# A change to a kernel

A Trainium2 kernel in Tile for eight cores. Each change is traced through the code before it is run; then its result is given, and at the end why.

## The inputs

From the reference program:

~~~python
D_MODEL = 1024
BATCH = 1
SEQ = 1024
DEPTH = 2
N_MIXERS = 2
N_ATTN_LAYERS = (DEPTH + 1) // 2
N_MLSTM_LAYERS = DEPTH // 2
ATTN_HEADS = 16
ATTN_HEAD_DIM = D_MODEL // ATTN_HEADS
DILATION_PATTERNS = ((128, 1), (512, 4), (2048, 16))
N_GROUPS = len(DILATION_PATTERNS)
ATTN_GROUP_WIDTH = ATTN_HEADS * ATTN_HEAD_DIM
ATTN_IN_WIDTH = 3 * N_GROUPS * ATTN_GROUP_WIDTH
REL_BUCKETS = 32
REL_MAX_DISTANCE = 2048
MLSTM_HEADS = 4
MLSTM_V_DIM = D_MODEL // MLSTM_HEADS
MLSTM_QK_DIM = MLSTM_V_DIM // 2
MLSTM_CHUNK = 64
CONV_WIDTH = 4
MLSTM_QK_WIDTH = 2 * MLSTM_HEADS * MLSTM_QK_DIM
MLSTM_VW = MLSTM_HEADS * MLSTM_V_DIM
MLSTM_IN_WIDTH = MLSTM_QK_WIDTH + MLSTM_VW + D_MODEL + 2 * MLSTM_HEADS
D_FF = 4 * D_MODEL
EPS = 1e-6
kernel_name = "hybrid_dilated_attn_mlstm_trunk"
_drawn_inputs = setup_float32
def setup_float32(seed: int = 0) -> dict:
    key = jax.random.key(0)
    ks = jax.random.split(key, 20)
    f32 = jnp.float32
    res_scale = (2.0 * DEPTH) ** -0.5
    nrm = lambda k, shape, sc: jax.random.normal(k, shape, f32) * sc
    f_bias = jnp.linspace(3.0, 6.0, MLSTM_HEADS, dtype=f32)
    gate_bias = jnp.concatenate([
        nrm(ks[9], (N_MLSTM_LAYERS, MLSTM_HEADS), 0.1),
        f_bias[None] + nrm(ks[10], (N_MLSTM_LAYERS, MLSTM_HEADS), 0.1)], axis=-1)
    return {
        "x": nrm(ks[0], (BATCH, SEQ, D_MODEL), 1.0),
        "mixer_norm": 1.0 + nrm(ks[1], (DEPTH, D_MODEL), 0.02),
        "mlp_norm": 1.0 + nrm(ks[2], (DEPTH, D_MODEL), 0.02),
        "rel_bias": nrm(ks[3], (REL_BUCKETS, N_GROUPS, ATTN_HEADS), 0.5),
        "attn_w_in": nrm(ks[4], (N_ATTN_LAYERS, D_MODEL, ATTN_IN_WIDTH), D_MODEL ** -0.5),
        "attn_q_gain": 1.0 + nrm(ks[5], (N_ATTN_LAYERS, N_GROUPS, ATTN_HEAD_DIM), 0.02),
        "attn_k_gain": 1.0 + nrm(ks[6], (N_ATTN_LAYERS, N_GROUPS, ATTN_HEAD_DIM), 0.02),
        "attn_w_out": nrm(ks[7], (N_ATTN_LAYERS, ATTN_GROUP_WIDTH, D_MODEL), ATTN_GROUP_WIDTH ** -0.5 * res_scale),
        "mlstm_w_in": nrm(ks[8], (N_MLSTM_LAYERS, D_MODEL, MLSTM_IN_WIDTH), D_MODEL ** -0.5),
        "mlstm_gate_bias": gate_bias,
        "mlstm_conv_w": nrm(ks[11], (N_MLSTM_LAYERS, CONV_WIDTH, MLSTM_QK_WIDTH), CONV_WIDTH ** -0.5),
        "mlstm_conv_b": nrm(ks[12], (N_MLSTM_LAYERS, MLSTM_QK_WIDTH), 0.02),
        "mlstm_out_gain": 1.0 + nrm(ks[13], (N_MLSTM_LAYERS, MLSTM_HEADS, MLSTM_V_DIM), 0.02),
        "mlstm_w_out": nrm(ks[14], (N_MLSTM_LAYERS, MLSTM_VW, D_MODEL), MLSTM_VW ** -0.5 * res_scale),
        "mlp_w_in": nrm(ks[15], (DEPTH, D_MODEL, D_FF), D_MODEL ** -0.5),
        "mlp_w_out": nrm(ks[16], (DEPTH, D_FF, D_MODEL), D_FF ** -0.5 * res_scale),
    }
def setup_float32(seed=0):
    import zlib
    import numpy as np
    out = dict(_drawn_inputs(seed))
    spreads = {}
    factors = {'mixer_norm': 7.587,
     'mlp_norm': 3.364,
     'attn_q_gain': 8.0,
     'attn_k_gain': 8.0,
     'mlstm_conv_b': 200.0,
     'mlstm_out_gain': 186.36}
    for name, (base, spread) in spreads.items():
        noise = np.random.default_rng([zlib.crc32(name.encode()), seed]).standard_normal(out[name].shape)
        drawn = base * np.exp(spread * noise) if base else spread * noise
        out[name] = __import__('jax').numpy.asarray(drawn.astype(out[name].dtype))
    for name, factor in factors.items():
        out[name] = (out[name] * factor).astype(out[name].dtype)
    return out
def setup_inputs():
    return {k: jnp.asarray(v).astype(jnp.bfloat16) for k, v in setup_float32(0).items()}
~~~

## The kernel

This version passes the check below. Parts that the changes do not touch are left out, as marked.

~~~python
import math
import numpy as np
import ml_dtypes
import concourse.bass as bass
from concourse import mybir
F16 = mybir.dt.float16
BF16 = mybir.dt.bfloat16
F32 = mybir.dt.float32
ACT = mybir.ActivationFunctionType
ALU = mybir.AluOpType
X = mybir.AxisListType.X
GROUPS = [list(range(8))]
NEG = -1.0e30
EPS = 1e-6
PATTERNS = ((128, 1), (512, 4), (2048, 16))
NRING, NLATE, GATE = 10, 3, 27
DIL = (1, 4, 8)
def input_shard_spec():
    return {"rel_bias": (None, None, ("core_a", "core_b", "hbm"))}
def _bucket(dist):
    d = np.maximum(dist.astype(np.float32), np.float32(1.0))
    large = 16 + (np.log(d / np.float32(16)) / np.float32(math.log(2048 / 16)) * np.float32(16)).astype(np.int32)
    large = np.minimum(large, 31)
    return np.where(dist < 16, dist, large)
# ... lines 25 to 44 left out
    for g, (_, dil) in enumerate(PATTERNS):
# ... lines 46 to 69 left out
class K:
    def __init__(self, tc, ins, outs):
        self.tc, self.nc, self.ins, self.out = tc, tc.nc, ins, outs[0]
    def ps(self, shape=(128, 512), dt=F32, name="ps"):
        return self.psum.tile(list(shape), dt, name=name, tag="b")
    def wchunk(self, src):
# ... lines 76 to 81 left out
        t = pool.tile([128, 4096], BF16, name="wch", tag="wch")
# ... lines 83 to 88 left out
    def spdma(self, **kw):
        return self.tc.keep_in_program_order(self.nc.sync.dma_start(**kw))
    def gate(self, src, tag):
        gd = self.nc.dram_tensor("gate_d" + tag, list(src.shape), src.dtype)
        self.spdma(out=gd[:, :], in_=src)
    def plan_ring(self):
        i = self.ins
        kp = lambda m: m.rearrange("(k p) n -> p k n", p=128)
        wo0 = i["attn_w_out"][0].rearrange("(R h i j) n -> h R i (j n)", R=8, h=2, i=16)
        wm, wo1 = i["mlstm_w_in"][0], i["mlstm_w_out"][0]
        w1 = lambda l: [kp(i["mlp_w_in"][l, :, c * 512:(c + 1) * 512]) for c in range(8)]
        w2r = [kp(i["mlp_w_out"][0, c * 512:(c + 1) * 512, :]) for c in range(8)]
        w2c = [kp(i["mlp_w_out"][1, c * 1024:(c + 1) * 1024, n * 512:(n + 1) * 512]) for n in range(2) for c in range(4)]
        self.ring = [wo0[0], wo0[1]] + w1(0) + w2r + [kp(wm[:, c * 512:(c + 1) * 512]) for c in (1, 2, 3, 0, 4, 5)] + \
                    [kp(wo1[:, c * 512:(c + 1) * 512]) for c in range(2)] + w1(1) + w2c
        self.issued, self.taken, self.gated = [], 0, True
    def issue(self, upto):
        while len(self.issued) < min(upto, len(self.ring)):
            self.issued.append(self.wchunk(self.ring[len(self.issued)]))
    def take(self, a):
        self.issue(min(self.taken + NRING + NLATE, GATE if self.gated else 99))
        t = self.issued[self.taken]
        self.taken += 1
        return t[:].rearrange("p (a b) -> p a b", a=a)
    def groups(self, W):
        return [(0, 3), (3, 3), (6, 2)] if W > 128 else [(0, 4), (4, 2), (6, 2)]
    def accs(self, W, name):
        return [self.ps((128, n, W), F32, name) for _, n in self.groups(W)]
    def residual(self, g, acc, scale, xres, xnew):
        m0, n = g
        self.nc.vector.scalar_tensor_tensor(out=xnew[:, m0:m0 + n, :], in0=acc[:], scalar=scale, in1=xres[:, m0:m0 + n, :], op0=ALU.mult, op1=ALU.add)
    def norm(self, x, W, gcol, lnb, hT, mask=None):
# ... lines 121 to 123 left out
        for i, (m0, n) in enumerate(gs):
            sq = p.tile([128, 4, W], BF16, name="nsq", tag="nsq", bufs=3)
# ... lines 126 to 128 left out
        ln = p.tile([128, W], F32, name="nln", tag="nln2", bufs=1)
        nc.scalar.activation(out=ln[:], in_=ssp[:], func=ACT.Ln, scale=1.0 / 1024, bias=self.eps[:, 0:1])
        rs = p.tile([128, W], F32, name="nrs", tag="nrs2", bufs=1)
# ... lines 132 to 136 left out
    def mlp_up(self, hT, W):
        nc, p = self.nc, self.mp
        hid = p.tile([128, 32 * 131], F16, name="hid", tag="hid", bufs=1)[:, 0:32 * W].rearrange("p (a b) -> p a b", a=32)
        for c in range(8):
# ... lines 141 to 151 left out
            for e in range(2):
                r = p.tile([128, 2, W], F16, name="mrelu", tag="mrelu", bufs=4)
# ... lines 154 to 159 left out
        gs, ac = self.groups(W), self.accs(W, "m2")
# ... lines 161 to 170 left out
    def mlp1(self, hT, xres):
        tc, nc, p = self.tc, self.nc, self.mp
        x3t = p.tile([128, 1024], F32, name="x3t", tag="go", bufs=1)
# ... lines 174 to 182 left out
        with tc.collective(replica_groups=GROUPS, shared_outs=[flat[:, 0:8192].bitcast(BF16)], sems=4) as cc:
            for n in range(2):
                ws = [self.take(8) for _ in range(4)]
                def mm(c, e):
                    for k in range(8):
                        nc.tensor.matmul(acs[2 * n + e][:], hid[:, c * 8 + k, :], ws[c][:, k, e * 256:e * 256 + 256], start=(c == 0 and k == 0), stop=(c == 3 and k == 7))
# ... lines 189 to 192 left out
                for e in range(2):
# ... lines 194 to 196 left out
                    xo = p.tile([128, 256], BF16, name="xo", tag="xo", bufs=4)
# ... lines 198 to 202 left out
    def attention(self):
        tc, nc, ins, ap = self.tc, self.nc, self.ins, self.ap
        pid = self.pid
        C = self.C
        x = ins["x"]
        qk = {}
        va = [ap.tile([128, 24, 128], F16, name=f"va{h}") for h in range(2)]
        ball = ap.tile([128, 12, 256], BF16, name="ball")
        for g in range(3):
            for w in range(2):
                for h in range(2):
                    qk[g, w, h] = ap.tile([128, 1024], F16, name=f"qk{g}{w}{h}")
        e2 = ap.tile([128, 8, 128], BF16, name="e2")
        oh = ap.tile([33, 6, 384], BF16, name="oh")
        rb = ap.tile([33, 6], BF16, name="rb")
        bp = tc.sbuf_pool(name="bp", bufs=1, reuse_waits="tile")
        bpool = bp.__enter__()
        wq = bpool.tile([128, 9, 8, 128], BF16, name="wq")
        xT = bpool.tile([128, 8, 1024], F16, name="xT")
# ... lines 222 to 224 left out
        nc.gpsimd.dma_start(out=rb[0:32, :], in_=ins["rel_bias"].rearrange("b g h -> b (g h)"))
        nc.gpsimd.dma_start(out=oh[:].rearrange("p a b -> p (a b)"), in_=C["oh"][:, :])
        self.late_consts()
        xst = [ep.tile([128, 1024], BF16, name=f"xst{i}") for i in range(8)]
        wsrc = ins["attn_w_in"][0].rearrange("(k p) (b c n) -> p b k c n", p=128, b=9, c=8)
        def loadx(i):
            nc.sync.dma_start(out=xst[i][:], in_=x[0, i * 128:(i + 1) * 128, :])
        def loadw(b):
            nc.sync.dma_start(out=wq[:, b, :, :], in_=wsrc[:, b, :, bass.ds(pid, 1), :].rearrange("p k c n -> p k (c n)"))
# ... lines 234 to 241 left out
        D = {}
        def sumsq(i):
            sa = ep.tile([128, 1], F32, name="xsa", tag="xsa", bufs=4)
            sb = ep.tile([128, 1], F32, name="xsb", tag="xsb", bufs=4)
            nc.scalar.activation(out=va[0][:, 0:4, :], in_=xst[i][:, 0:512].rearrange("p (a b) -> p a b", a=4), func=ACT.Square, accum_out=sa[:])
            nc.vector.tensor_tensor_reduce(out=va[1][:, 0:4, :].rearrange("p a b -> p (a b)"), in0=xst[i][:, 512:1024], in1=xst[i][:, 512:1024],
                                           scale=1.0 / 1024, scalar=EPS, op0=ALU.mult, op1=ALU.add, accum_out=sb[:])
            return sa, sb
        def diag(i, ss):
            ln = ep.tile([128, 1], F32, name="nln", tag="nln", bufs=4)
            rs = ep.tile([128, 1], F32, name="nrs", tag="nrs", bufs=4)
            nc.scalar.activation(out=ln[:], in_=ss[0][:], func=ACT.Ln, scale=1.0 / 1024, bias=ss[1][:, 0:1])
            nc.scalar.activation(out=rs[:], in_=ln[:], func=ACT.Exp, scale=-0.5)
            D[i] = ep.tile([128, 128], F16, name="xD", tag="xD", bufs=8)
            nc.vector.tensor_scalar(out=D[i][:], in0=self.id16[:], scalar1=rs[:, 0:1], scalar2=None, op0=ALU.mult)
        def evict(k, half, t):
            o, g = xT[:, k, half * 512:(half + 1) * 512], self.vecT[:, k:k + 1]
            if k % 2 == 0:
                nc.scalar.activation(out=o, in_=t[:], func=ACT.Copy, scale=g)
            else:
                nc.vector.tensor_scalar(out=o, in0=t[:], scalar1=g, scalar2=None, op0=ALU.mult)
        def xtrans(t, k, i):
            nc.tensor.matmul(t[:, (i % 4) * 128:(i % 4 + 1) * 128], xst[i][:, k * 128:(k + 1) * 128], D[i][:], start=True, stop=True)
        with tc.manual_schedule(engines={nc.vector.engine, nc.scalar.engine}):
            for i in range(4):
                diag(i, sumsq(i))
# ... lines 268 to 272 left out
            for k in range(7):
                xtrans(tiles[k], k, 3)
            tiles.append(self.ps(name="xtp"))
            for i in range(4):
                xtrans(tiles[7], 7, i)
            for k in range(8):
                evict(k, 0, tiles[k])
        for i in range(4, 8):
            diag(i, sumsq(i))
        for g in range(3):
            for w in range(2):
                for h in range(2):
                    t = qk[g, w, h]
                    lo, aug = (64, 64) if h == 0 else (0, 0)
                    nc.gpsimd.memset(t[lo:lo + 64, :], 0.0)
                    if w == 1:
                        nc.gpsimd.memset(t[aug:aug + 1, :], 1.0)
        nc.gpsimd.memset(va[0][:, :, 64:128], 1.0)
        nc.gpsimd.memset(va[1][:, :, 0:64], 1.0)
        def perm(apx, g):
            return apx if g == 0 else apx.rearrange("p (i r) -> p r i", r=DIL[g])
        def dst(t, rows, g, half):
            if g == 0:
                return t[rows, half * 512:(half + 1) * 512]
            return t[rows, :].rearrange("p (r h i) -> p r h i", r=DIL[g], h=2)[:, :, half, :]
        sqp = tc.sbuf_pool(name="sqp", bufs=1, reuse_waits="tile")
        e1p = sqp.__enter__()
        pend = []
        def finish():
            if not pend:
                return
            g, w, half, acc, sq = pend.pop()
            sp = self.ps(name="ssps")
            nc.tensor.matmul(sp[:], self.blk16[:], sq[:], start=True, stop=True)
            rs = e1p.tile([128, 512], F32, name="qrs", tag="qrs", bufs=2)
            nc.scalar.activation(out=rs[:], in_=sp[:], func=ACT.Ln, scale=256.0 / 64, bias=self.eps[:, 0:1])
            nc.scalar.activation(out=rs[:], in_=rs[:], func=ACT.Exp, scale=-0.5)
            for h in range(2):
                r = slice(h * 64, h * 64 + 64)
                nc.vector.scalar_tensor_tensor(
                    out=dst(qk[g, w, h], r, g, half), in0=perm(acc[r, :], g), scalar=self.qkg[r, w * 3 + g:w * 3 + g + 1],
                    in1=perm(rs[r, :], g), op0=ALU.mult, op1=ALU.mult)
        def unit(g, w, half):
            acc = self.ps(name="qkps")
            for k in range(8):
                nc.tensor.matmul(acc[:], wq[:, w * 3 + g, k, :], xT[:, k, half * 512:(half + 1) * 512], start=(k == 0), stop=(k == 7))
            sq = e1p.tile([128, 512], F16, name="sq", tag="sq", bufs=2)
            nc.scalar.activation(out=sq[:], in_=acc[:], func=ACT.Square, scale=1.0 / 16)
            finish()
            pend.append((g, w, half, acc, sq))
        def vtok(g, b, k):
            if g == 0:
                return xT[:, k, b * 128:(b + 1) * 128]
            if g == 1:
                r, n = b // 2, b % 2
                return xT[:, k, :].rearrange("p (i r) -> p r i", r=4)[:, r, n * 128:(n + 1) * 128]
            return xT[:, k, :].rearrange("p (i r) -> p r i", r=8)[:, b, :]
        def vunit(g, b4):
            acc = self.ps((128, 4, 128), F32, "vps")
            for bb in range(4):
                for k in range(8):
                    nc.tensor.matmul(acc[:, bb, :], vtok(g, b4 * 4 + bb, k), wq[:, 6 + g, k, :], start=(k == 0), stop=(k == 7))
            o = g * 8 + b4 * 4
            nc.vector.tensor_copy(out=va[0][:, o:o + 4, 0:64], in_=acc[:, :, 0:64])
            nc.scalar.copy(out=va[1][:, o:o + 4, 64:128], in_=acc[:, :, 64:128])
        m2s = {}
        def spass(g):
            m2 = ap.tile([128, 2, 8, 2], F32, name="m2", tag="m2", bufs=3)
            nc.gpsimd.memset(m2[:], NEG)
            m2s[g] = m2
            for h in range(2):
                q, kk = qk[g, 0, h], qk[g, 1, h]
                bS = ball[:, (g * 2 + h) * 2 + 1, :]
                if g < 2:
                    for u in range(4):
                        sp = self.ps((128, 4, 128), F32, "sps")
                        first = (u == 0) if g == 0 else True
                        for e in range(2):
                            b = u * 2 + e
                            qs = q[:, b * 128:(b + 1) * 128]
                            if first and e == 0:
                                o = sp[:, 1, :]
                                nc.tensor.matmul(o, self.idf[:], bS[:, 128:256], start=True, stop=False)
                                nc.tensor.matmul(o, qs, kk[:, b * 128:(b + 1) * 128], start=False, stop=True)
                            else:
                                o = sp[:, 2 * e:2 * e + 2, :].rearrange("p a b -> p (a b)")
                                nc.tensor.matmul(o, self.idf[:], bS, start=True, stop=False)
                                nc.tensor.matmul(o, qs, kk[:, (b - 1) * 128:(b + 1) * 128], start=False, stop=True)
                        s0 = 1 if first else 0
                        nc.vector.tensor_reduce(out=m2[:, h, u * 2:u * 2 + 2, :].rearrange("p a b -> p (a b)")[:, s0:4], in_=sp[:, s0:4, :], axis=X, op=ALU.max)
                else:
                    for u in range(2):
                        sp = self.ps((128, 4, 128), F32, "sps")
                        for e in range(4):
                            b = u * 4 + e
                            nc.tensor.matmul(sp[:, e, :], self.idf[:], bS[:, 128:256], start=True, stop=False)
                            nc.tensor.matmul(sp[:, e, :], q[:, b * 128:(b + 1) * 128], kk[:, b * 128:(b + 1) * 128], start=False, stop=True)
                        nc.vector.tensor_reduce(out=m2[:, h, u * 4:u * 4 + 4, 0], in_=sp[:], axis=X, op=ALU.max)
        mT = {}
        def mtrans(g):
            mx = ap.tile([128, 128], BF16, name="mx", tag="mx", bufs=3)
            nc.gpsimd.memset(mx[:], 0.0)
            m2 = m2s[g]
            nc.vector.tensor_tensor(out=mx[:, 0:16].rearrange("p (h b) -> p h b", h=2), in0=m2[:, :, :, 0], in1=m2[:, :, :, 1], op=ALU.max)
            tp = self.ps((128, 128), BF16, "mtp")
            nc.tensor.transpose(tp[:], mx[:], self.idb[:])
            mT[g] = ap.tile([128, 128], BF16, name="mt", tag="mt", bufs=3)
            nc.vector.tensor_copy(out=mT[g][:], in_=tp[:])
        def xhalf1(ks):
            for k in ks:
                t = self.ps(name="xtp1")
                for i in range(4, 8):
                    xtrans(t, k, i)
                evict(k, 1, t)
        def jmax():
            negM = e1p.tile([128, 1024], F16, name="negM")
            for half in range(2):
                bc = self.negb[half]
                a0 = e1p.tile([128, 512], F32, name="ma", tag="qrs", bufs=2)
                nc.scalar.copy(out=a0[:], in_=bc[0][:])
                a1 = e1p.tile([128, 512], F32, name="mb", tag="qrs", bufs=2)
                v4 = lambda t: t.rearrange("p (r i) -> p r i", r=4)
                w4 = lambda t: t.rearrange("p (i r) -> p r i", r=4)
                v8 = lambda t: t.rearrange("p (r i) -> p r i", r=8)
                w8 = lambda t: t.rearrange("p (i r) -> p r i", r=8)
                nc.vector.tensor_tensor(out=w4(a1[:]), in0=v4(bc[1][:]), in1=w4(a0[:]), op=ALU.min)
                nc.vector.tensor_tensor(out=w8(negM[:, half * 512:(half + 1) * 512]), in0=v8(bc[2][:]), in1=w8(a1[:]), op=ALU.min)
            for h in range(2):
                for g in (2, 1, 0):
                    row = 64 if h == 0 else 0
                    s = negM[row:row + 1, :]
                    d = qk[g, 0, h][row:row + 1, :]
                    if g > 0:
                        s = s.rearrange("p (i r) -> p r i", r=DIL[g])
                        d = d.rearrange("p (r i) -> p r i", r=DIL[g])
                    eng = (nc.gpsimd.tensor_copy, nc.scalar.copy, nc.vector.tensor_copy)[g]
                    eng(out=d, in_=s)
        unit(0, 0, 0)
        unit(0, 1, 0)
        unit(1, 0, 0)
        xhalf1((0, 1, 2))
        unit(1, 1, 0)
        xhalf1((3, 4, 5))
        unit(2, 0, 0)
        xhalf1((6, 7))
        bd = nc.dram_tensor("bias_d", [6, 6 * 384], BF16)
        tsb = ep.tile([6, 6 * 384], BF16, name="tsb")
        ohf = oh[:].rearrange("p a b -> p (a b)")
        for c in range(5):
            lo, hi = c * 512, min(c * 512 + 512, 2304)
            t = self.ps((6, 512), F32, "bps")
            nc.tensor.matmul(t[:, 0:hi - lo], rb[:], ohf[:, lo:hi], start=True, stop=True)
            (nc.scalar.copy if c % 2 else nc.vector.tensor_copy)(out=tsb[:, lo:hi], in_=t[:, 0:hi - lo])
        nc.gpsimd.dma_start(out=bd[:, :], in_=tsb[:])
        bv = ball[:].rearrange("p (g h v) c -> g v p h c", g=3, h=2)
        for g in range(3):
            for rev in range(2):
                off = (g * 2) * 2304 + (rev * 3 + g) * 384 + (128 if rev == 0 else 127)
                nc.gpsimd.dma_start(out=bv[g, rev], in_=bass.AP(bd, off - 127, [[1, 128], [2304, 2], [1, 256]]))
        nc.gpsimd.dma_start(out=e2[:].rearrange("p a b -> p (a b)"), in_=C["e2"][:, :])
        self.gate(ball[0:1, 11, 0:64], "0")
        self.issue(NRING)
        unit(2, 1, 0)
        unit(0, 0, 1)
        unit(0, 1, 1)
        unit(1, 0, 1)
        unit(1, 1, 1)
        spass(0)
        self.make_vec()
        unit(2, 0, 1)
        unit(2, 1, 1)
        mtrans(0)
        spass(1)
        finish()
        spass(2)
        vunit(0, 0)
        vunit(0, 1)
        mtrans(1)
        vunit(1, 0)
        mtrans(2)
        vunit(1, 1)
        self.negb = self.maxcast(mT, e2)
        jmax()
        vunit(2, 0)
        vunit(2, 1)
        sqp.__exit__(None, None, None)
        e0.__exit__(None, None, None)
        bp.__exit__(None, None, None)
        self.wp2cm = tc.sbuf_pool(name="wp2", bufs=NLATE, side="right", reuse_waits="tile")
        self.wp2 = self.wp2cm.__enter__()
        cp = tc.sbuf_pool(name="cp", bufs=1, reuse_waits="tile")
        cpool = cp.__enter__()
        xown = cpool.tile([128, 1024], BF16, name="xown")
        xh = cpool.tile([128, 1024], BF16, name="xh")
        nc.gpsimd.memset(xh[:], 0.0)
        self.spdma(out=xown[:], in_=x[0, bass.ds(pid * 128, 128), :])
        self.spdma(out=xh[0:3, :], in_=x[0, bass.ds((pid * 128 + 1021) % 1024, 3), :])
        self.issue(NRING + NLATE)
        yw = cpool.tile([128, 8, 131], F16, name="yw")
        yd = nc.dram_tensor("y_d", [2, 8, 64, 131], F16)
        fin0 = None
        ycm = tc.collective(replica_groups=GROUPS, shared_outs=[self.yall[0][:], self.yall[1][:]], sems=2)
        ycc = ycm.__enter__()
        def yfinish(h, pv):
            nr = slice(0, 64) if h == 0 else slice(64, 128)
            dr = slice(64, 128) if h == 0 else slice(0, 64)
            for half in range(2):
                rec = cpool.tile([128, 512], F32, name="rec", tag="rec", bufs=2)
# ... lines 481 to 494 left out
        def xwindow():
            th = self.ps((128, 8, 4), BF16, "x0h")
            for k in range(8):
                nc.tensor.matmul(th[:, k, 0:3], xh[:, k * 128:(k + 1) * 128], self.idb[:, 0:3], is_transpose=True, start=True, stop=True)
            nc.vector.tensor_copy(out=self.x0T[:, :, 0:3], in_=th[:, :, 0:3])
            t = self.ps((128, 8, 128), BF16, "x0p")
            for k in range(8):
                nc.tensor.transpose(t[:, k, :], xown[:, k * 128:(k + 1) * 128], self.idb[:])
            nc.vector.tensor_copy(out=self.x0T[:, :, 3:131], in_=t[:])
        for h in range(2):
            pv = [self.ps(name="pv") for _ in range(2)]
            started = [False, False]
            def mm(bank, o, lhsT, rhs):
                nc.tensor.matmul(o, lhsT, rhs, start=not started[bank], stop=False, skip_group_check=True)
                started[bank] = True
# ... lines 510 to 517 left out
            def pvs():
                g, un, pos, pt = queue.pop(0)
                for (kb, qb, nq), o0 in zip(un, pos):
                    vv = va[h][:, g * 8 + kb, :]
                    if g == 0:
                        for e in range(nq):
                            b = qb + e
                            mm(b // 4, pv[b // 4][:, (b % 4) * 128:(b % 4 + 1) * 128], vv, pt[:, o0 + e * 128:o0 + (e + 1) * 128])
                    elif g == 1:
                        r, n0 = qb // 2, qb % 2
                        for e in range(nq):
                            mm(n0 + e, pv[n0 + e][:].rearrange("p (i r) -> p r i", r=4)[:, r, :], vv, pt[:, o0 + e * 128:o0 + (e + 1) * 128])
                    else:
                        for half in range(2):
                            mm(half, pv[half][:].rearrange("p (i r) -> p r i", r=8)[:, qb, :], vv, pt[:, o0 + half * 64:o0 + half * 64 + 64])
            for g, un in units:
                q, kk = qk[g, 0, h], qk[g, 1, h]
                sp = self.ps(name="stps")
                off, pos = 0, []
                for (kb, qb, nq) in un:
                    n = nq * 128
                    o = sp[:, off:off + n]
                    nc.tensor.matmul(o, self.idf[:], ball[:, (g * 2 + h) * 2, 0:n], start=True, stop=False)
                    nc.tensor.matmul(o, kk[:, kb * 128:(kb + 1) * 128], q[:, qb * 128:qb * 128 + n], start=False, stop=True)
                    pos.append(off)
                    off += n
                pt = cpool.tile([128, 512], F16, name="pt", tag="pt", bufs=4)
                nc.scalar.activation(out=pt[:, 0:off], in_=sp[:, 0:off], func=ACT.Exp)
                queue.append((g, un, pos, pt))
                if h == 1 and len(queue) == 3 and fin0 is not None:
                    fin0()
                    fin0 = None
                    xwindow()
                if len(queue) > 2:
# ... lines 552 to 554 left out
            if h == 0:
                fin0 = lambda pv=pv: yfinish(0, pv)
            else:
                yfinish(1, pv)
        ycm.__exit__(None, None, None)
        cp.__exit__(None, None, None)
    def maxcast(self, mT, e2):
        nc = self.nc
        res = []
        for half in range(2):
            bc = []
            for g in range(3):
                t = self.ps(name="mbc")
                for bb in range(4):
                    if g == 0:
                        nc.tensor.matmul(t[:, bb * 128:(bb + 1) * 128], e2[:, half * 4 + bb, :], mT[g][:], start=True, stop=True)
                    elif g == 1:
                        nc.tensor.matmul(t[:, bb * 128:(bb + 1) * 128], e2[:, bb * 2 + half, :], mT[g][:], start=True, stop=True)
                    else:
                        for bx in (2 * bb, 2 * bb + 1):
                            nc.tensor.matmul(t[:, bx * 64:(bx + 1) * 64], e2[:, bx, :], mT[g][:, half * 64:(half + 1) * 64], start=True, stop=True)
                bc.append(t)
            res.append(bc)
        return res
    def make_vec0(self):
        nc = self.nc
        t = self.ps((128, 16), F32, "vecp0")
        nc.tensor.matmul(t[:], self.vec0[:], self.id16[:, 0:16], start=True, stop=True)
        nc.vector.tensor_copy(out=self.vecT[:, 0:8], in_=t[:, 0:8])
        nc.vector.tensor_scalar(out=self.qkg[:, 0:3], in0=t[:, 8:11], scalar1=0.125, scalar2=None, op0=ALU.mult)
        nc.vector.tensor_copy(out=self.qkg[:, 3:6], in_=t[:, 11:14])
    def make_vec(self):
        nc = self.nc
        t = self.ps((128, 128), F32, "vecp")
        nc.tensor.matmul(t[:], self.vec[:], self.id16[:], start=True, stop=True)
        nc.vector.tensor_copy(out=self.vecT[:, 8:80], in_=t[:, 8:80])
        self.cbh = self.pp.tile([128, 8], F32, name="cbh")
        nc.vector.tensor_scalar(out=self.cbh[:], in0=self.vecT[:, 64:72], scalar1=0.5, scalar2=None, op0=ALU.mult)
    def mlstm(self, x2, x3):
        tc, nc, ins, mp, pp = self.tc, self.nc, self.ins, self.mp, self.pp
        C = self.C
        hT = mp.tile([128, 8, 131], F16, name="hT", tag="hT", bufs=1)
        self.norm(x2, 131, 8, self.lnb[:, 0:1], hT, mask=self.cm[:, 16:19])
        qkp = mp.tile([128, 8, 131], F16, name="qkp")
        qks = mp.tile([128, 8, 128], F16, name="qks")
        def qkproj(t0):
            w = self.take(8)
            for t2 in range(2):
                acc = self.ps((128, 2, 131), F32, "qkps2")
                for e in range(2):
                    c = (t2 * 2 + e) * 128
                    for k in range(8):
                        nc.tensor.matmul(acc[:, e, :], w[:, k, c:c + 128], hT[:, k, :], start=(k == 0), stop=(k == 7))
                (nc.scalar.copy if t2 else nc.vector.tensor_copy)(out=qkp[:, t0 + t2 * 2:t0 + t2 * 2 + 2, :], in_=acc[:])
        def conv(t0):
            cps = self.ps((128, 4, 128), F32, "cps")
            for t in range(t0, t0 + 4):
                for j in range(4):
                    nc.tensor.matmul(cps[:, t - t0, :], self.cdiag[:, t, j, :], qkp[:, t, j:j + 128], start=(j == 0), stop=(j == 3))
            self.cps = cps
        def tables(name):
            tc.keep_in_program_order(nc.scalar.preload_act_table_set(name))
# ... lines 617 to 619 left out
        gt = mp.tile([128, 8], F32, name="gt")
        nc.vector.tensor_tensor(out=gt[:], in0=gp[:], in1=self.gb[:], op=ALU.add)
        li, fx = gt[:, 0:4], gt[:, 4:8]
        ab = mp.tile([128, 4], F32, name="gab")
        nc.scalar.activation(out=ab[:], in_=fx, func=ACT.Abs)
        ex = mp.tile([128, 4], F32, name="gex")
        nc.scalar.activation(out=ex[:], in_=ab[:], func=ACT.Exp, scale=-1.0)
        sp = mp.tile([128, 4], F32, name="gsp")
# ... lines 628 to 630 left out
        lf = mp.tile([128, 4], F32, name="glf")
# ... lines 632 to 635 left out
        ABs = mp.tile([128, 8], F32, name="ABs")
        a = mp.tile([128, 4], F32, name="ga")
        nc.vector.tensor_tensor(out=a[:], in0=li, in1=bps[:, 0:4], op=ALU.subtract)
        dg = mp.tile([128, 4, 128], F32, name="gdg")
        for h in range(4):
            nc.vector.tensor_scalar(out=dg[:, h, :], in0=self.id32[:], scalar1=a[:, h:h + 1], scalar2=None, op0=ALU.mult)
        b = mp.tile([128, 4], F32, name="gb8")
        nc.vector.tensor_copy(out=b[:], in_=bps[:, 0:4])
        nc.vector.tensor_copy(out=ABs[:, 4:8], in_=bps[:, 4:8])
        vaug = mp.tile([128, 4, 257], F16, name="vaug")
        nc.gpsimd.memset(vaug[:, :, 256:257], 1.0)
        def vproj(n):
            acc = self.ps((128, 2, 256), F32, "vps2")
            w = self.take(8)
            for k in range(8):
                nc.tensor.matmul(acc[:].rearrange("p a b -> p (a b)"), hT[:, k, 3:131], w[:, k, :], start=(k == 0), stop=(k == 7))
            nc.vector.tensor_copy(out=vaug[:, 2 * n, 0:256], in_=acc[:, 0, :])
            nc.scalar.copy(out=vaug[:, 2 * n + 1, 0:256], in_=acc[:, 1, :])
# ... lines 654 to 665 left out
        ws = mp.tile([128, 4], F32, name="gws")
        nc.vector.tensor_tensor(out=ws[:], in0=a[:], in1=ABs[:, 0:4], op=ALU.subtract)
        wse = mp.tile([128, 4], F32, name="gwse")
# ... lines 669 to 675 left out
        stx = mp.tile([128, 1028], F16, name="stx")
        kw = mp.tile([128, 4, 128], F16, name="kw")
# ... lines 678 to 692 left out
        abc = mp.tile([128, 4, 128], F32, name="gabc")
        nc.scalar.copy(out=abc[:], in_=abp[:])
        qkproj(0)
        gl = mp.tile([128, 4, 128], F32, name="ggl")
        for h in range(4):
            nc.vector.tensor_tensor_scan(out=gl[:, h, :], data0=abc[:, h, :], data1=abc[:, h, :], initial=NEG, op0=ALU.max, op1=ALU.max)
        glt = mp.tile([128, 4], F32, name="gglt")
        jk = dg
        nc.gpsimd.tensor_tensor(out=jk[:], in0=gl[:], in1=self.id32[:].unsqueeze(1).to_broadcast([128, 4, 128]), op=ALU.mult)
        conv(0)
        qth = mp.tile([128, 4, 128], F32, name="qth")
        for t in range(4):
            nc.scalar.activation(out=qth[:, t, :], in_=self.cps[:, t, :], func=ACT.Tanh, bias=self.cbh[:, t:t + 1], scale=0.5)
        E = mp.tile([128, 4, 128], F32, name="gE")
# ... lines 707 to 709 left out
        r1 = mp.tile([8, 9, 4], F32, name="gr1")
        r2 = mp.tile([8, 8, 4], F32, name="gr2")
# ... lines 712 to 721 left out
        go = mp.tile([128, 1024], F32, name="go", tag="go", bufs=1)
        def ogate(n):
            acc = self.ps(name="ops")
            w = self.take(8)
            for k in range(8):
                nc.tensor.matmul(acc[:], hT[:, k, 3:131], w[:, k, :], start=(k == 0), stop=(k == 7))
            nc.scalar.activation(out=go[:, n * 512:(n + 1) * 512], in_=acc[:], func=ACT.Tanh, scale=0.5)
            nc.gpsimd.tensor_scalar(out=go[:, n * 512:(n + 1) * 512], in0=go[:, n * 512:(n + 1) * 512], scalar1=1.0, scalar2=None, op0=ALU.add)
# ... lines 730 to 732 left out
        gam = mp.tile([128, 8, 4], F32, name="ggam")
        nc.vector.tensor_tensor(out=gam[:], in0=abb[:, 0:8, :], in1=cm[:, 8:16].unsqueeze(2).to_broadcast([128, 8, 4]), op=ALU.add)
        P = mp.tile([128, 4], F32, name="gP")
        nc.vector.tensor_reduce(out=P[:], in_=gam[:].rearrange("p r h -> p h r"), axis=X, op=ALU.max)
        nc.vector.tensor_scalar(out=P[:], in0=P[:], scalar1=0.0, scalar2=None, op0=ALU.max)
        wd = mp.tile([128, 8, 4], F32, name="gwd")
        nc.vector.tensor_tensor(out=wd[:], in0=gam[:], in1=P[:].unsqueeze(1).to_broadcast([128, 8, 4]), op=ALU.subtract)
        wr = mp.tile([128, 8, 4], F32, name="gwr")
        nc.scalar.activation(out=wr[:], in_=wd[:], func=ACT.Exp)
        Pp = mp.tile([128, 4], F32, name="gPp")
        nc.vector.tensor_tensor(out=Pp[:], in0=P[:], in1=abb[:, 8, :], op=ALU.add)
        nc.vector.tensor_reduce(out=glt[:], in_=jk[:], axis=X, op=ALU.add)
        G = mp.tile([128, 4], F32, name="gG")
        nc.vector.tensor_tensor(out=G[:], in0=glt[:], in1=Pp[:], op=ALU.max)
        dd = mp.tile([128, 3, 4], F32, name="gdd")
# ... lines 748 to 750 left out
        fe = mp.tile([128, 3, 4], F32, name="gfe")
# ... lines 752 to 754 left out
        W = mp.tile([128, 4, 128], F16, name="Wi")
        for h in range(4):
            nc.tensor.matmul(st[:, h, :], qks[:, 4 + h, :], qks[:, h, :], start=True, stop=True)
        qs = mp.tile([128, 32 * 131], F16, name="qsc", tag="hid", bufs=1)[:, 0:28 * 128].rearrange("p (a b) -> p a b", a=28)
# ... lines 759 to 762 left out
        f2 = mp.tile([128, 4], F32, name="gf2")
# ... lines 764 to 766 left out
        nl = mp.tile([128, 4, 257], F32, name="nl")
# ... lines 768 to 771 left out
        yt = mp.tile([128, 1024], F16, name="ym")
        yT = mp.tile([128, 8, 128], F16, name="yT2")
        nt = mp.tile([128, 4, 257], F32, name="nn")
        ss = mp.tile([128, 4], F32, name="hss")
        dn = mp.tile([128, 4], F32, name="hdn")
# ... lines 777 to 779 left out
        def heads(hb):
            hs = slice(2 * hb, 2 * hb + 2)
            for h in (2 * hb, 2 * hb + 1):
# ... lines 783 to 786 left out
                j = mp.tile([128, 256], BF16, name="hj", tag="hj", bufs=2)
# ... lines 788 to 790 left out
            rd = mp.tile([128, 2], F32, name="rd", tag="rd", bufs=2)
            nc.vector.reciprocal(out=rd[:], in_=dn[:, hs])
            v1 = mp.tile([128, 2], F32, name="v1", tag="v1", bufs=2)
# ... lines 794 to 797 left out
            rr = mp.tile([128, 2], F32, name="rr", tag="rr", bufs=2)
            nc.vector.tensor_tensor(out=rr[:], in0=rd[:], in1=v1[:], op=ALU.mult)
            rrs.append(rr)
        def scale(hb):
            rr = rrs[hb]
            for e in range(2):
                h = 2 * hb + e
                nc.vector.scalar_tensor_tensor(out=yt[:, h * 256:(h + 1) * 256], in0=nt[:, h, 0:256], scalar=rr[:, e:e + 1], in1=go[:, h * 256:(h + 1) * 256], op0=ALU.mult, op1=ALU.mult)
        def ytrans(n):
            t = self.ps((128, 4, 128), F16, "ytp")
            for k in range(4):
                nc.tensor.transpose(t[:, k, :], yt[:, (n * 4 + k) * 128:(n * 4 + k + 1) * 128], self.id16[:])
            nc.vector.tensor_tensor(out=yT[:, n * 4:n * 4 + 4, :], in0=t[:], in1=self.og[:, n * 4:n * 4 + 4].unsqueeze(2).to_broadcast([128, 4, 128]), op=ALU.mult)
        def wo1(js, m):
            for j in js:
                nc.tensor.matmul(wacc[m // 4][:, m % 4, :], wo[m // 4][:, j, m % 4 * 128:(m % 4 + 1) * 128], yT[:, j, :],
                                 start=(j == 0 and m % 4 == 0), stop=(j == 7), skip_group_check=True)
# ... lines 815 to 829 left out
    def build(self):
# ... lines 831 to 834 left out
        with tc.sbuf_pool(name="pp", bufs=1) as pp, tc.sbuf_pool(name="wp", bufs=NRING) as wp, tc.psum_pool(name="psum", bufs=8) as psum:
            self.pp, self.wp, self.psum = pp, wp, psum
            self.plan_ring()
            def const(name, shape, dt, key=None):
                t = pp.tile(shape, dt, name=name)
                nc.gpsimd.dma_start(out=t[:], in_=C[key or name][:, :])
                return t
            self.eps = pp.tile([128, 1], F32, name="eps")
            nc.vector.memset(self.eps[:], EPS)
            self.lnb = pp.tile([128, 2], F32, name="lnb")
            nc.vector.memset(self.lnb[:, 0:1], 0.0)
            nc.vector.memset(self.lnb[:, 1:2], math.log(0.125))
            self.id16 = pp.tile([128, 128], F16, name="id16")
            nc.scalar.dma_start(out=self.id16[:], in_=C["id16"][:, :])
            self.vec0 = pp.tile([128, 128], BF16, name="vec0")
# ... lines 850 to 854 left out
            self.vec = pp.tile([128, 128], BF16, name="vec")
            nc.vector.memset(self.vec[:], 0.0)
            self.vecT = pp.tile([128, 86], F32, name="vecT")
            self.qkg = pp.tile([128, 6], F32, name="qkg")
            def vload(r, src):
                nc.gpsimd.dma_start(out=self.vec[r:r + src.shape[0], 0:src.shape[1]], in_=src)
            def late_consts():
                self.blk16 = const("blk16", [128, 128], F16)
                vload(8, rows(ins["mixer_norm"][1:2, :]))
                vload(16, rows(ins["mlp_norm"][:, :]))
                vload(32, rows(ins["mlstm_conv_w"][0]))
                vload(64, rows(ins["mlstm_conv_b"][:, :]))
                vload(72, rows(ins["mlstm_out_gain"].rearrange("a h v -> a (h v)")))
                self.idb = const("idb", [128, 128], BF16)
                self.idf = const("idf", [128, 128], BF16)
                self.oneb = const("oneb", [128, 128], BF16)
                self.wg = pp.tile([128, 8, 8], BF16, name="wg")
                nc.gpsimd.dma_start(out=self.wg[:], in_=ins["mlstm_w_in"][0, :, 3072:3080].rearrange("(k p) n -> p k n", p=128))
            self.late_consts = late_consts
            self.x0T = pp.tile([128, 8, 131], BF16, name="x0T")
            self.yall = [pp.tile([128, 4 * 131], F16, name=f"yall{h}") for h in range(2)]
# ... lines 876 to 878 left out
            with tc.sbuf_pool(name="mp", bufs=1, reuse_waits="tile") as mp:
# ... lines 880 to 884 left out
                self.cm = mp.tile([128, 20], F32, name="cm")
                nc.sync.dma_start(out=self.cm[:], in_=C["cm"][bass.ds(pid, 1), :, :].rearrange("a b c -> (a b) c"))
                self.dl = mp.tile([8, 16], F32, name="dl")
                nc.gpsimd.dma_start(out=self.dl[:], in_=C["dl"][:, :])
                self.lm = mp.tile([8, 1], F32, name="lm")
                nc.gpsimd.dma_start(out=self.lm[:], in_=C["lm"][bass.ds(pid, 1), :, :].rearrange("a b c -> (a b) c"))
                self.gb = mp.tile([128, 8], BF16, name="gbias")
                nc.gpsimd.dma_start(out=self.gb[:], in_=ins["mlstm_gate_bias"][0:1, :].to_broadcast([128, 8]))
                self.og = mp.tile([128, 8], F32, name="og")
                nc.gpsimd.tensor_scalar(out=self.og[:], in0=self.vecT[:, 72:80], scalar1=0.5, scalar2=None, op0=ALU.mult)
                self.cdiag = mp.tile([128, 8, 4, 128], BF16, name="cdiag")
# ... lines 896 to 898 left out
                x1 = mp.tile([128, 8, 131], F32, name="x1")
                x2 = mp.tile([128, 8, 131], F32, name="x2")
                self.ABr = mp.tile([8, 8], F32, name="ABr")
                self.sall = mp.tile([128, 8, 1028], F16, name="sall")
# ... lines 903 to 915 left out
                hT = mp.tile([128, 8, 131], F16, name="hT", tag="hT", bufs=1)
# ... lines 917 to 923 left out
                hT = mp.tile([128, 8, 128], F16, name="hTf", tag="hTf", bufs=1)
# ... lines 925 to 927 left out
    def mconst(self, name, dt):
        t = self.mp.tile([128, 128], dt, name=name)
        self.nc.gpsimd.dma_start(out=t[:], in_=self.C[name][:, :])
        return t
    def dbg(self, name, t):
        if not DBG:
            return
        W = t.shape[2]
        d = self.nc.dram_tensor(name, [128, 8, W], F32)
        self.nc.gpsimd.dma_start(out=d[:, :, :], in_=t[:])
DBG = True
def kernel(tc, ins, outs):
    K(tc, ins, outs).build()
~~~

## The check

Each version is built for the chip and then run in the instruction-level simulator with its race detector on. The run must end, and the outputs must be finite and agree with the reference within bounds. A version can fail by a data race, a semaphore race, a deadlock, NaN or inf, wrong values, a read of memory that it has not written, or a refusal by the build. The simulator fills memory that was never written with NaN and refuses most reads of bytes that still belong to an earlier tile. Tile gives a tile its slot at its first write; tiles of one tag take their slots in the order in which the code first writes them, while other ready work may be reordered; a deadlock over slots is found when the kernel is built. The race detector takes semaphore waits and drains, with what follows from them, as order. Queue order serves between TensorE's matmuls and transposes, except in the row-tile case below; on another engine it does not order a compute instruction's write after an earlier compute instruction's read, whatever the distance. It also counts as data races, when nothing orders them, two engines on one PSUM bank and 32-partition quadrant, reads included; two matmuls from different row tiles of one tiling mode into one bank and quadrant; and two Pool instructions in which different Q7 cores both read or both write the same 16 partitions, the cores being counted from each operand's start partition. A wait on an engine's compute instruction covers its earlier compute instructions. Most reads of SBUF or PSUM bytes last written under another tensor's name are refused, padding included.

## Change 1, to the kernel above

~~~diff
--- before.py
+++ after.py
@@ -222,9 +222,9 @@
         e0 = tc.sbuf_pool(name="e0", bufs=1, reuse_waits="tile")
         ep = e0.__enter__()
         nc.vector.memset(rb[:], 1.0)
+        self.late_consts()
         nc.gpsimd.dma_start(out=rb[0:32, :], in_=ins["rel_bias"].rearrange("b g h -> b (g h)"))
         nc.gpsimd.dma_start(out=oh[:].rearrange("p a b -> p (a b)"), in_=C["oh"][:, :])
-        self.late_consts()
         xst = [ep.tile([128, 1024], BF16, name=f"xst{i}") for i in range(8)]
         wsrc = ins["attn_w_in"][0].rearrange("(k p) (b c n) -> p b k c n", p=128, b=9, c=8)
         def loadx(i):
@@ -263,8 +263,12 @@
         def xtrans(t, k, i):
             nc.tensor.matmul(t[:, (i % 4) * 128:(i % 4 + 1) * 128], xst[i][:, k * 128:(k + 1) * 128], D[i][:], start=True, stop=True)
         with tc.manual_schedule(engines={nc.vector.engine, nc.scalar.engine}):
-            for i in range(4):
-                diag(i, sumsq(i))
+            ss = {}
+            for i in range(5):
+                if i < 4:
+                    ss[i] = sumsq(i)
+                if i:
+                    diag(i - 1, ss[i - 1])
             tiles = [self.ps(name="xtp") for _ in range(7)]
             for i in range(3):
                 for k in range(7):
@@ -277,8 +281,6 @@
                 xtrans(tiles[7], 7, i)
             for k in range(8):
                 evict(k, 0, tiles[k])
-        for i in range(4, 8):
-            diag(i, sumsq(i))
         for g in range(3):
             for w in range(2):
                 for h in range(2):
@@ -287,8 +289,6 @@
                     nc.gpsimd.memset(t[lo:lo + 64, :], 0.0)
                     if w == 1:
                         nc.gpsimd.memset(t[aug:aug + 1, :], 1.0)
-        nc.gpsimd.memset(va[0][:, :, 64:128], 1.0)
-        nc.gpsimd.memset(va[1][:, :, 0:64], 1.0)
         def perm(apx, g):
             return apx if g == 0 else apx.rearrange("p (i r) -> p r i", r=DIL[g])
         def dst(t, rows, g, half):
@@ -327,53 +327,44 @@
                 r, n = b // 2, b % 2
                 return xT[:, k, :].rearrange("p (i r) -> p r i", r=4)[:, r, n * 128:(n + 1) * 128]
             return xT[:, k, :].rearrange("p (i r) -> p r i", r=8)[:, b, :]
-        def vunit(g, b4):
+        def vgen(g, b4):
             acc = self.ps((128, 4, 128), F32, "vps")
             for bb in range(4):
                 for k in range(8):
                     nc.tensor.matmul(acc[:, bb, :], vtok(g, b4 * 4 + bb, k), wq[:, 6 + g, k, :], start=(k == 0), stop=(k == 7))
+                if bb < 3:
+                    yield
             o = g * 8 + b4 * 4
-            nc.vector.tensor_copy(out=va[0][:, o:o + 4, 0:64], in_=acc[:, :, 0:64])
+            nc.scalar.copy(out=va[0][:, o:o + 4, 0:64], in_=acc[:, :, 0:64])
             nc.scalar.copy(out=va[1][:, o:o + 4, 64:128], in_=acc[:, :, 64:128])
+            yield
         m2s = {}
-        def spass(g):
-            m2 = ap.tile([128, 2, 8, 2], F32, name="m2", tag="m2", bufs=3)
-            nc.gpsimd.memset(m2[:], NEG)
-            m2s[g] = m2
+        def sgen(g):
+            m2 = m2s[g] = ap.tile([128, 16], F32, name="m2", tag="m2", bufs=3)
+            per = 4 if g == 2 else 2
             for h in range(2):
                 q, kk = qk[g, 0, h], qk[g, 1, h]
                 bS = ball[:, (g * 2 + h) * 2 + 1, :]
-                if g < 2:
-                    for u in range(4):
-                        sp = self.ps((128, 4, 128), F32, "sps")
-                        first = (u == 0) if g == 0 else True
-                        for e in range(2):
-                            b = u * 2 + e
-                            qs = q[:, b * 128:(b + 1) * 128]
-                            if first and e == 0:
-                                o = sp[:, 1, :]
-                                nc.tensor.matmul(o, self.idf[:], bS[:, 128:256], start=True, stop=False)
-                                nc.tensor.matmul(o, qs, kk[:, b * 128:(b + 1) * 128], start=False, stop=True)
-                            else:
-                                o = sp[:, 2 * e:2 * e + 2, :].rearrange("p a b -> p (a b)")
-                                nc.tensor.matmul(o, self.idf[:], bS, start=True, stop=False)
-                                nc.tensor.matmul(o, qs, kk[:, (b - 1) * 128:(b + 1) * 128], start=False, stop=True)
-                        s0 = 1 if first else 0
-                        nc.vector.tensor_reduce(out=m2[:, h, u * 2:u * 2 + 2, :].rearrange("p a b -> p (a b)")[:, s0:4], in_=sp[:, s0:4, :], axis=X, op=ALU.max)
-                else:
-                    for u in range(2):
-                        sp = self.ps((128, 4, 128), F32, "sps")
-                        for e in range(4):
-                            b = u * 4 + e
-                            nc.tensor.matmul(sp[:, e, :], self.idf[:], bS[:, 128:256], start=True, stop=False)
-                            nc.tensor.matmul(sp[:, e, :], q[:, b * 128:(b + 1) * 128], kk[:, b * 128:(b + 1) * 128], start=False, stop=True)
-                        nc.vector.tensor_reduce(out=m2[:, h, u * 4:u * 4 + 4, 0], in_=sp[:], axis=X, op=ALU.max)
+                for u in range(8 // per):
+                    sp = self.ps((128, 512), F32, "sps")
+                    todo = []
+                    for e in range(per):
+                        b = u * per + e
+                        n = 1 if g == 2 or (b == 0 if g == 0 else b % 2 == 0) else 2
+                        o = sp[:, e * (512 // per):e * (512 // per) + n * 128]
+                        nc.tensor.matmul(o, q[:, b * 128:(b + 1) * 128], kk[:, (b + 1 - n) * 128:(b + 1) * 128], start=True, stop=True)
+                        todo.append((o, n, b))
+                    for o, n, b in todo:
+                        jk = e1p.tile([128, 256], BF16, name="sjk", tag="sjk", bufs=2)
+                        nc.vector.tensor_tensor_reduce(out=jk[:, 0:n * 128], in0=o, in1=bS[:, 256 - n * 128:256], scale=1.0, scalar=NEG,
+                                                       op0=ALU.add, op1=ALU.max, accum_out=m2[:, h * 8 + b:h * 8 + b + 1])
+                    yield
         mT = {}
         def mtrans(g):
             mx = ap.tile([128, 128], BF16, name="mx", tag="mx", bufs=3)
             nc.gpsimd.memset(mx[:], 0.0)
             m2 = m2s[g]
-            nc.vector.tensor_tensor(out=mx[:, 0:16].rearrange("p (h b) -> p h b", h=2), in0=m2[:, :, :, 0], in1=m2[:, :, :, 1], op=ALU.max)
+            nc.vector.tensor_copy(out=mx[:, 0:16], in_=m2[:])
             tp = self.ps((128, 128), BF16, "mtp")
             nc.tensor.transpose(tp[:], mx[:], self.idb[:])
             mT[g] = ap.tile([128, 128], BF16, name="mt", tag="mt", bufs=3)
@@ -408,7 +399,13 @@
                     eng = (nc.gpsimd.tensor_copy, nc.scalar.copy, nc.vector.tensor_copy)[g]
                     eng(out=d, in_=s)
         unit(0, 0, 0)
+        for i in (4, 5):
+            diag(i, sumsq(i))
         unit(0, 1, 0)
+        for i in (6, 7):
+            diag(i, sumsq(i))
+        nc.gpsimd.memset(va[0][:, :, 64:128], 1.0)
+        nc.gpsimd.memset(va[1][:, :, 0:64], 1.0)
         unit(1, 0, 0)
         xhalf1((0, 1, 2))
         unit(1, 1, 0)
@@ -436,25 +433,44 @@
         unit(0, 0, 1)
         unit(0, 1, 1)
         unit(1, 0, 1)
+        for c in range(6):
+            t = self.ps(name="flip")
+            bb = ball[:, 2 * c:2 * c + 2, :].rearrange("p a b -> p (a b)")
+            nc.tensor.matmul(t[:], self.idf[:], bb, start=True, stop=True)
+            nc.scalar.copy(out=bb, in_=t[:])
+        def adv(it, n):
+            for _ in range(n):
+                next(it, None)
+        vq = (x for a in ((1, 0), (1, 1), (2, 0), (2, 1)) for x in vgen(*a))
+        s0, s1, s2 = sgen(0), sgen(1), sgen(2)
+        adv(s0, 2)
         unit(1, 1, 1)
-        spass(0)
+        adv(s0, 2)
+        adv(vq, 1)
+        unit(2, 0, 1)
+        adv(s0, 2)
+        adv(vq, 1)
+        unit(2, 1, 1)
+        adv(s0, 3)
+        adv(vq, 1)
         self.make_vec()
-        unit(2, 0, 1)
-        unit(2, 1, 1)
+        finish()
         mtrans(0)
-        spass(1)
-        finish()
-        spass(2)
-        vunit(0, 0)
-        vunit(0, 1)
+        for _ in range(8):
+            adv(s1, 1)
+            adv(vq, 1)
+        adv(s1, 1)
         mtrans(1)
-        vunit(1, 0)
+        for _ in range(5):
+            adv(s2, 1)
+            adv(vq, 1)
         mtrans(2)
-        vunit(1, 1)
+        adv(vq, 9)
         self.negb = self.maxcast(mT, e2)
         jmax()
-        vunit(2, 0)
-        vunit(2, 1)
+        for b4 in range(2):
+            for _ in vgen(0, b4):
+                pass
         sqp.__exit__(None, None, None)
         e0.__exit__(None, None, None)
         bp.__exit__(None, None, None)
@@ -534,15 +550,26 @@
                 q, kk = qk[g, 0, h], qk[g, 1, h]
                 sp = self.ps(name="stps")
                 off, pos = 0, []
+                bias = ball[:, (g * 2 + h) * 2, :]
                 for (kb, qb, nq) in un:
                     n = nq * 128
                     o = sp[:, off:off + n]
-                    nc.tensor.matmul(o, self.idf[:], ball[:, (g * 2 + h) * 2, 0:n], start=True, stop=False)
-                    nc.tensor.matmul(o, kk[:, kb * 128:(kb + 1) * 128], q[:, qb * 128:qb * 128 + n], start=False, stop=True)
+                    if g == 2:
+                        nc.tensor.matmul(o, self.idb[:], bias[:, 0:n], start=True, stop=False)
+                    nc.tensor.matmul(o, kk[:, kb * 128:(kb + 1) * 128], q[:, qb * 128:qb * 128 + n], start=g < 2, stop=True)
                     pos.append(off)
                     off += n
+                src = sp
+                if g < 2:
+                    src = cpool.tile([128, 512], F32, name="sT", tag="sT", bufs=3)
+                    if off == 512:
+                        v = lambda t: t[:].rearrange("p (a b) -> p a b", a=2)
+                        nc.vector.tensor_tensor(out=v(src), in0=v(sp), in1=bias.unsqueeze(1).to_broadcast([128, 2, 256]), op=ALU.add)
+                    else:
+                        for o0, (_, _, nq) in zip(pos, un):
+                            nc.vector.tensor_tensor(out=src[:, o0:o0 + nq * 128], in0=sp[:, o0:o0 + nq * 128], in1=bias[:, 0:nq * 128], op=ALU.add)
                 pt = cpool.tile([128, 512], F16, name="pt", tag="pt", bufs=4)
-                nc.scalar.activation(out=pt[:, 0:off], in_=sp[:, 0:off], func=ACT.Exp)
+                nc.scalar.activation(out=pt[:, 0:off], in_=src[:, 0:off], func=ACT.Exp)
                 queue.append((g, un, pos, pt))
                 if h == 1 and len(queue) == 3 and fin0 is not None:
                     fin0()
~~~

### Trace

1. The hunks in diff order.
   - a. `self.late_consts()` moves ahead of the `rb` and `oh` loads on the Pool DMA queue.
   - b. `sumsq`/`diag` for blocks 0 to 3 are skewed by one, inside the manual schedule.
   - c. `diag(4..7)` and the two `va` memsets move to after `unit(0, 0, 0)` and `unit(0, 1, 0)`.
   - d. `vunit` becomes generator `vgen`, and both evictions run on ScalarE.
   - e. `spass` becomes `sgen`. Bias is added by `tensor_tensor_reduce`, with new tag `sjk` and `m2` as [128, 16].
   - f. `mtrans` copies `m2` into `mx`.
   - g. Six in-place `flip` rounds run over `ball`.
   - h. The order becomes interleaved through `adv`.
   - i. In the final attention loop, bias for g < 2 is added on VectorE into tag `sT` (3 bufs), and g == 2 uses `idb`.

2. Hunk a. `rb` is set by `nc.vector.memset(rb[:], 1.0)`, then rows 0:32 by DMA. Row 32 stays 1.0. The constants are written under their own names in `pp`, and the `vec` memset comes earlier in `build`. Only DMA timing changes.

3. Hunk b. i=0 gives sumsq(0). i=1 gives sumsq(1), diag(0). i=3 gives sumsq(3), diag(2). i=4 gives diag(3) alone. Two pairs of `xsa`/`xsb` are live against bufs=4. ScalarE order is Square0, Square1, Ln0, Exp0 and so on. Ln0 needs `sb` of block 0, which VectorE issues first. Is there a wait cycle between the engines? VectorE's scaling of D[0] follows its reduce 1, which needs only `xst[1]`, so none forms.

4. Hunk c. `sumsq` scribbles on `va[0][:, 0:4, :]` and `va[1][:, 0:4, :]`. Would the ones be overwritten? The last scribble is sumsq(7), ahead of both memsets in code, and the first `vgen` is far later and touches only the complementary columns. D[4..7] are first read by `xhalf1((0, 1, 2))`, after all four `diag` calls. Eight `xD` buffers hold D[0..7].

5. Hunk d. Each `acc` is one bank. All 32 matmuls are traced before the two ScalarE copies, so no engine reads the bank between matmul groups. Each 128-column group starts with `start=True`. That clears written-bits over the bank but not data, and earlier groups are already complete. Both copies read PSUM on ScalarE, which is legal.

6. Hunk e, indices. For g=0, b=0: n=1, `o = sp[:, 0:128]`, keys 0:128, bias 128:256. For b=1: n=2, `o = sp[:, 256:512]`, keys 0:256, bias 0:256. For b=7: keys 768:1024. For g=1, even b has n=1 and odd b has n=2. For g=2, `512 // per` is 128 and n=1. All match the block and key choice of the removed code. Accumulator columns `h * 8 + b` run 0 to 15, so every column of `m2` is written without the old memset.

7. Is there a bank conflict inside `sgen`? `todo` postpones the reduces until all matmuls of the bank are traced. Tile tracks dependences per bank between engines, so the first reduce waits for the last matmul too. The next user of the slot comes only after release.

8. Are the operands of `tensor_tensor_reduce` legal? in0 is in PSUM and in1 is bf16 in SBUF, so only one input is in PSUM. The accumulator is fp32, and the bf16 output is junk. The same instruction in `sumsq` uses `scalar` as the initial value, so NEG is a correct seed for max. Query row 64 (h=0) or 0 (h=1) is still zero, since `jmax` comes later.

9. Hunk f. `mx[:, 0:16]` has order h, b as before, and `mx` is zeroed elsewhere. The bf16 rounding of the maximum happens at the same place as before.

10. Hunk g. The load gives row p the address `off - 127 + p + c`. With `idf` reversing rows, row p becomes `off - p + c`, the Toeplitz form. Six rounds of two blocks cover 0 to 11, each exactly one 2 KiB bank. A permutation of bf16 values goes back to bf16 exactly. The ScalarE copy over `bb` depends on the matmul that reads it. The gate DMA from `ball` is an earlier read that Tile also orders. All later readers must then see unflipped rows: `sgen` reads directly, attention g < 2 reads directly, and g == 2 uses `idb`. No printed use of `idf` with `ball` remains.

11. Hunk h, counts. `sgen(0)` has 8 yields, and 2+2+2+3 = 9 calls exhaust it. `sgen(1)` has 8, with 9 calls. `sgen(2)` has 4, with 5 calls. `vq` has 16, with 1+1+1+8+5+9 = 25 calls. Everything completes before `maxcast`, and `vgen(0, 0)` and `vgen(0, 1)` are drained in full afterwards. All 24 blocks of `va` are written.

12. Are `qk` values finished before `sgen` reads them? `unit(1, 0, 1)` calls `finish` for (0,1,1), before `adv(s0, 2)`. (1,1,1) finishes inside `unit(2, 0, 1)`, and (2,1,1) in the bare `finish()`, before s1 and s2 start. `mtrans(0)` follows the end of s0. The genexpr variable `x` has its own scope, so `x[0, bass.ds(...)]` later still names the input.

13. Could the PSUM slots deadlock? The first `vq` accumulator stays open over about 12 other `b` tiles: units 4, s0 4, vecp, ssps, mtp and one s1 tile. A strict rotation over 8 slots would block. Slots are taken from a free pool, though, and `pv` in the attention loop is likewise held while a long run of `stps` tiles passes. Live at once are `vq`, the pending `acc`, the unit `acc`, `ssps` and a few `sps`. Apart from a unit's `acc`, whose last reader in `finish` needs a later `ssps`, each short tile is released by readers needing no later slot. In `jmax` six `mbc` tiles are held, and no `vq` tile is then open.

14. Space. `sjk` adds 2 × 512 = 1024 B and `m2` shrinks by 3 × 64. Printed tiles at that point: `wp` 81920, `ap` about 51500, `bp` 34816, `ep` about 23200, `sqp` 8192, `pp` about 6700, in all about 206300. The new total is near 207200 of about 212,800, with lines 850-854 and 876-878 unseen. `sT` adds 6144 in `cp`, where `bp`, `ep` and `sqp` have been freed (66 KB) against 24 KB for `wp2` and under 25 KB for `cp`.

15. Hunk i. For g < 2 each score matmul stands alone with `start=True`. For g == 2 bias starts and the score accumulates. With off == 512 the bias is repeated twice over 256 columns. Is that right for every unit? Two entries with nq = 2 fit. A unit such as (2, 1, 1) or (1, 1, 1, 1) would also reach 512 and receive wrong bias. The definition of `units` lies in left-out lines 510-517, so this cannot be settled. The `else` branch does provide for mixed units such as 2+1. `src` is fully written over 0:off before Exp, and the addition reads one PSUM input.

16. Weighing. No printed line yields a race, an unwritten read or a slot cycle. The riskiest new access is the in-place flip of `ball`, closed by the matmul-to-copy dependence and by the matching switch of all readers. Residual risk lies in the packing of 512-wide units and in the SBUF sum. The forecast is a pass.

Verdict before the run: it passes the check (chance of passing: 83 in 100).

### Result

The version passed the check.

## Why change 1 passed

A near version produced NaN or inf:

~~~text
concourse.bass_interp.WorkerFailure: Worker process crashed during simulation: 1 (exit code 1), 2 (exit code 1), 3 (exit code 1), 4 (exit code 1), 5 (exit code 1), 6 (exit code 1), 7 (exit code 1), 8 (exit code 1)
Worker 1 raised bass_rust.NonfiniteError: dt.float32@pv_1184_set+32768:[[512, 64], [1, 512]]_acted has 3 nonfinite elements, 0.0091552734375%
(The other workers' errors are in this exception's `raised`, and on stderr.)
~~~

From that version to this one:

~~~diff
--- before.py
+++ after.py
@@ -290,6 +290,4 @@
                     if w == 1:
                         nc.gpsimd.memset(t[aug:aug + 1, :], 1.0)
-        nc.gpsimd.memset(va[0][:, :, 64:128], 1.0)
-        nc.gpsimd.memset(va[1][:, :, 0:64], 1.0)
         def perm(apx, g):
             return apx if g == 0 else apx.rearrange("p (i r) -> p r i", r=DIL[g])
@@ -407,4 +405,6 @@
         for i in (6, 7):
             diag(i, sumsq(i))
+        nc.gpsimd.memset(va[0][:, :, 64:128], 1.0)
+        nc.gpsimd.memset(va[1][:, :, 0:64], 1.0)
         unit(1, 0, 0)
         xhalf1((0, 1, 2))
~~~

The easiest place to break is the double use of `va`. `sumsq` uses it as scratch: `Square` writes all 128 columns of `va[0][:, 0:4, :]`, and `tensor_tensor_reduce` does the same to `va[1][:, 0:4, :]`. The same tiles must later hold ones in `va[0][:, :, 64:128]` and `va[1][:, :, 0:64]`, which make the P·V matmul produce the softmax denominators. `vgen` rewrites only the other halves. Here both memsets stand after `diag(i, sumsq(i))` for (6, 7), so the ones are the last write, and Tile keeps that write order.

In the near version the memsets stood before `unit(0, 0, 0)`, while `sumsq(4)` to `sumsq(7)` came after. Blocks 0 to 3, half of group 0's eight blocks, kept squares of x (scaled ones in `va[1]`) in place of ones. The access is ordered and written, so there was no race and no unwritten read, only wrong denominators. The message names `pv` at +32768 with rows of 512, which is partition 64 onwards: the `dr` half for h = 0. It counts 3 nonfinite values out of 64 × 512 = 32768. Likely a few queries weighted almost only keys whose stored square was about zero, and the activation in `yfinish`, whose lines are left out, turned that into a nonfinite value. The deciding rule is that Tile keeps overlapping writes in program order, so the last one wins; which write is last is read from the code.

On a chip. No chip run of this version is shown, and a pass in the simulator leaves that open.

The trace in hindsight. The forecast was right. Step 4 decided it: it asked whether the ones would be overwritten and closed that with "The last scribble is sumsq(7), ahead of both memsets in code", exactly the order the near version lacked. Step 16 nevertheless ranked the flip of `ball` as riskiest.

Step 10's "`idf` reversing rows" rested on the left-out constants, and step 15 left the packing of `units` open. Step 13 relied on slots coming from a free pool, and step 14's total on printed tiles, with some lines unseen. The pass settles all four for the simulator: the build found space and no slot cycle, and the outputs, which depend on the bias, agree with the reference within its bounds.

To carry over. When a memset of constants or a scratch write to the same tile is moved, list every write to those columns in program order and check that the constants are the last one before the matmul reads them.
